# A change to a kernel

A Trainium2 kernel in Tile. Each change is traced through the code before it is run; then its result is given, and at the end why.

## The inputs

From the reference program:

~~~python
D_MODEL = 2048
BATCH = 1
SEQ = 256
DEPTH = 2
HEAD_DIM = 128
N_HEADS_NA = 6
N_HEADS_DIL = 6
N_HEADS_MEM = 4
W_NA = N_HEADS_NA * HEAD_DIM
W_DIL = N_HEADS_DIL * HEAD_DIM
W_MEM = N_HEADS_MEM * HEAD_DIM
MIX_WIDTH = W_NA + W_DIL + W_MEM
IN_SPLITS = (W_NA,) * 4 + (W_DIL,) * 4 + (W_MEM,) * 2
IN_COLS = sum(IN_SPLITS)
N_MEM = 256
GRID_W = 64
NA_WIN_ROWS = 8
NA_WIN_COLS = 16
NA_QCOL_BLOCK = 16
NA_KCOL_BLOCK = 32
DIL_CONFIGS = ((128, 1), (512, 4), (2048, 16))
ROPE_THETA = 10000.0
EPS = 1e-6
NEG = -1e30
SCALE = HEAD_DIM ** -0.5
DEPTH_2 = 1
CHUNK = 64
Q_BLOCK = 128
SSM_WIDTH = 1024
SSM_GROUP = 16
SSM_GROUPS = SSM_WIDTH // SSM_GROUP
SSM_STATE = 64
ATTN_WIDTH = 1024
N_HEADS = 8
HEAD_DIM_2 = ATTN_WIDTH // N_HEADS // 2
V_DIM = 2 * HEAD_DIM_2
IN_WIDTH = SSM_WIDTH + 3 * ATTN_WIDTH + 2 * D_MODEL
_FF_RAW = -(-8 * D_MODEL // 3)
D_FF = -(-_FF_RAW // 256) * 256
N_BUCKETS = 32
MAX_DISTANCE = 128
RMS_EPS = 1e-6
SUBLN_EPS = 1e-5
_drawn_inputs = setup_inputs
def setup_inputs(seed=0):
    out = dict(first_inputs(seed))
    for name, value in second_inputs(seed + 1).items():
        if name != "x":
            out[name + "_2"] = value
    return out
def setup_inputs(seed=0):
    import zlib
    import numpy as np
    out = dict(_drawn_inputs(seed))
    spreads = {}
    factors = {'norm_g': 8.0,
     'na_rpb': 8.0,
     'mem_norm_g': 8.0,
     'norm1_w_2': 3.316,
     'lam_re_2': 64.0,
     'lam_im_2': 40.84,
     'log_step_2': 41.456,
     'ssm_b_re_2': 57.08,
     'ssm_b_im_2': 56.408,
     'ssm_c_re_2': 57.84,
     'ssm_c_im_2': 57.168,
     'b_glu_2': 31.977,
     'q_norm_w_2': 6.792,
     'k_norm_w_2': 6.297,
     'lambda_q1_2': 52.485,
     'lambda_k1_2': 22.852,
     'subln_w_2': 7.052,
     'norm2_w_2': 4.179,
     'lambda_q2_2': 8.0,
     'lambda_k2_2': 8.0}
    for name, (base, spread) in spreads.items():
        noise = np.random.default_rng([zlib.crc32(name.encode()), seed]).standard_normal(out[name].shape)
        drawn = base * np.exp(spread * noise) if base else spread * noise
        out[name] = __import__('jax').numpy.asarray(drawn.astype(out[name].dtype))
    for name, factor in factors.items():
        out[name] = (out[name] * factor).astype(out[name].dtype)
    return out
~~~

## The kernel

This version passes the check below. Parts that the changes do not touch are left out, as marked.

~~~python
import math
from collections import deque
from contextlib import ExitStack
import numpy as np
import concourse.bass as bass
import concourse.tile as tile
from concourse import mybir
from concourse.masks import make_identity
F32 = mybir.dt.float32
F32R = mybir.dt.float32r
AF = mybir.ActivationFunctionType
ALU = mybir.AluOpType
AX = mybir.AxisListType
PSUM = bass.MemoryType.PSUM
DRAM = bass.MemoryType.DRAM
T = 256
D = 2048
EPS = 1e-6
# ... lines 19 to 24 left out
GELU_C = math.sqrt(2.0 / math.pi)
# ... lines 26 to 28 left out
AHEAD = 3
WBUFS = 5
HALVES = ((0, 6), (6, 11))
# ... lines 32 to 50 stand in the diff
            self.step()
class Split:
    def __init__(self, pool, n, tag):
        self.hi = [pool.tile([128, 4, T], F32R, tag=f"{tag}h{i}", name=f"{tag}h{i}") for i in range(n)]
        self.lo = [pool.tile([128, 4, T], F32R, tag=f"{tag}l{i}", name=f"{tag}l{i}") for i in range(n)]
        self.ready = [0] * n
    def fresh(self):
        self.ready = [0] * len(self.ready)
class Stream:
    def __init__(self, nc, plan, wpool, spool):
        self.nc, self.wpool, self.spool = nc, wpool, spool
        self.src = [(w, j) for w in plan for j in range(w.shape[0])]
        self.loaded = deque()
        self.nload = 0
        self.nsplit = 0
        self.pieces = {}
    def load(self, upto):
        while self.nload < min(upto, len(self.src)):
            src, j = self.src[self.nload]
            w = self.wpool.tile([128, 2, 512], F32, tag="w", name="w")
            self.nc.sync.dma_start(out=w, in_=src[j])
            self.loaded.append(w)
            self.nload += 1
    def split(self, upto):
        nc = self.nc
        while self.nsplit < min(upto, len(self.src)):
            self.load(self.nsplit + WBUFS)
            w = self.loaded.popleft()
            hi = self.spool.tile([128, 2, 512], F32R, tag="whi", name="whi")
            lo = self.spool.tile([128, 2, 512], F32R, tag="wlo", name="wlo")
            nc.scalar.copy(hi, w)
# ... lines 82 to 84 left out
def build(tc, nc, A, out, upto=99):
    ctx = ExitStack()
    with ctx:
        ctx.enter_context(tc.manual_schedule())
        _build(ctx, tc, nc, A, out, upto)
def _build(ctx, tc, nc, A, out, upto):
    pool = lambda name, bufs=1, **k: ctx.enter_context(tc.tile_pool(name=name, bufs=bufs, **k))
# ... lines 92 to 97 left out
    stg_p = pool("stg", 4)
    head_p = pool("head", 2)
    sm_p = pool("small", 6)
    bias_p = pool("bias", 2)
    scratch = pool("scratch", 1, space=DRAM)
    bg = Bg(2)
# ... lines 104 to 110 stand in the diff
    VMG = vec[:, 32:48]
    VN1 = vec[:, 48:64]
    VN2 = vec[:, 64:80]
    wqk = const.tile([128, 1], F32, name="wqk")
    nc.vector.tensor_tensor(out=wqk, in0=vec[:, 80:81], in1=vec[:, 81:82], op=ALU.mult)
    nc.vector.tensor_scalar(out=wqk, in0=wqk, scalar1=0.125, scalar2=None, op0=ALU.mult)
    sub8 = const.tile([128, 1], F32, name="sub8")
    nc.vector.tensor_scalar(out=sub8, in0=vec[:, 82:83], scalar1=0.8, scalar2=None, op0=ALU.mult)
    plan = [A["w_mem"][l, c] for l in range(2) for c in range(2)]
    for l in range(2):
        plan += [A["w_in1"][l, c] for c in range(14)]
        plan += [A["w_out1"][l, c] for c in range(4)]
    w2, wp, wa = A["w_in2"], A["w_ps"], A["w_pa"]
    plan += [w2[c] for c in range(10)] + [A["w_glu"][c] for c in range(2)] + [wp[0], wa[0]]
    for j in range(1, 4):
        plan += [w2[8 + 2 * j], w2[9 + 2 * j], wp[j], wa[j]]
    plan += [A["w_out2"][c] for c in range(4)]
    for a, b in HALVES:
        for c in range(a, b):
            plan += [A["w_gate"][c], A["w_up"][c]]
        plan += [A["w_down"][c, 2 * a:2 * b] for c in range(4)]
    st = Stream(nc, plan, wpool, spool)
    pos = [0]
    def att(shape):
        p = att_ps.tile([128, 512], F32, tag="att", name="att")
        n = int(np.prod(shape))
        names = " ".join("abc"[: len(shape)])
        if len(shape) == 1:
            return p[:, 0:n]
        return p[:, 0:n].rearrange(f"p ({names}) -> p {names}", **dict(zip("abc", shape)))
    def linear(src, evac, nk=None):
        ng = nk or len(src.hi)
        ps = lin_ps.tile([128, 2, 512], F32, tag="lin", name="lin")
        nkt = 4 * ng
        for kt in range(nkt):
            g = kt // 4
            if kt % 4 == 0:
                bg.until(lambda: src.ready[g] >= 4)
            i = pos[0] // 2
            st.split(i + 1 + AHEAD)
            hi, lo = st.pieces[i]
            j = pos[0] % 2
            for th in range(2):
                xh = src.hi[g][:, kt % 4, th * 128:(th + 1) * 128]
                xl = src.lo[g][:, kt % 4, th * 128:(th + 1) * 128]
                o = ps[:, th, :]
                nc.tensor.matmul(o, xh, hi[:, j, :], start=(kt == 0), stop=False)
                nc.tensor.matmul(o, xh, lo[:, j, :], start=False, stop=False)
                nc.tensor.matmul(o, xl, hi[:, j, :], start=False, stop=(kt == nkt - 1))
            pos[0] += 1
            if j == 1:
                del st.pieces[i]
            if kt == nkt - 1:
                evac(ps)
            bg.step()
    def to_split(src, dst, kts, scale):
        ps = att([2, 256])
# ... lines 168 to 180 left out
        else:
            for k in range(2):
                s = scale[:, kts + k:kts + k + 1]
                nc.scalar.activation(hi[:, k, :], ps[:, k, :], AF.Copy, scale=s)
                nc.vector.scalar_tensor_tensor(out=lo[:, k, :], in0=ps[:, k, :], scalar=s, in1=hi[:, k, :].bitcast(F32), op0=ALU.mult, op1=ALU.subtract)
        dst.ready[g] += 2
# ... lines 187 to 189 left out
    def sumsq(src, ss, c):
        for th in range(2):
            junk = head_p.tile([128, 512], F32, tag="junk", name="junk")
            nc.scalar.activation(junk, src[:, th, :], AF.Square, accum_out=ss[:, th, c:c + 1])
    def prep(src, c, dst, scale, ss):
        if ss is not None:
            sumsq(src, ss, c)
            yield
        for h in range(2):
            yield from to_split(blocks(src, 2 * h), dst, 4 * c + 2 * h, scale)
    def rstd_of(ss, rs, n, eps):
        m = sm_p.tile([128, 2], F32, tag="ms", name="ms")
        nc.vector.reduce_sum(out=m, in_=ss, axis=AX.X)
        nc.vector.tensor_scalar(out=m, in0=m, scalar1=1.0 / n, scalar2=eps, op0=ALU.mult, op1=ALU.add)
        nc.gpsimd.tensor_tensor(out=rs, in0=m, in1=mhalf[:, 0:2], op=ALU.pow)
    x = [res.tile([128, 2, 512], F32, name=f"x{c}") for c in range(4)]
    hT = Split(res, 4, "hT")
    ss = res.tile([128, 2, 4], F32, name="ss")
    rs = res.tile([128, 2], F32, name="rs")
    rsh = res.tile([128, 2], F32, name="rsh")
    rsf = res.tile([128, 2], F32, name="rsf")
    ssf = res.tile([128, 2, 4], F32, name="ssf")
    a4 = res.tile([128, 2, 2, 32], F32, name="a4")
    def rstd_task(ss, eps=EPS):
        rstd_of(ss, rs, D, eps)
        nc.gpsimd.tensor_scalar(out=rsh, in0=rs, scalar1=0.5, scalar2=None, op0=ALU.mult)
    b1 = ExitStack()
    p1 = b1.enter_context(tc.tile_pool(name="b1", bufs=1))
    yT = Split(p1, 4, "yT")
    mkT = [p1.tile([128, 4, 256], F32, name=f"mkT{l}") for l in range(2)]
# ... lines 220 to 240 stand in the diff
        nc.vector.tensor_tensor(out=x[c][:, 1, :], in0=x[c][:, 1, :], in1=fg, op=ALU.mult)
        yield
        yield from prep(x[c], c, hT, VN1, ss)
        if c == 3:
            rstd_of(ssf, rsf, D, EPS)
            m = sm_p.tile([128, 2], F32, tag="ms", name="ms1")
            nc.vector.reduce_sum(out=m, in_=ss, axis=AX.X)
            nc.vector.tensor_tensor(out=m, in0=m, in1=rsf, op=ALU.mult)
            nc.vector.tensor_tensor(out=m, in0=m, in1=rsf, op=ALU.mult)
            nc.vector.tensor_scalar(out=m, in0=m, scalar1=1.0 / D, scalar2=EPS, op0=ALU.mult, op1=ALU.add)
            nc.gpsimd.tensor_tensor(out=rs, in0=m, in1=mhalf[:, 0:2], op=ALU.pow)
            nc.gpsimd.tensor_tensor(out=rs, in0=rs, in1=rsf, op=ALU.mult)
# ... lines 253 to 265 stand in the diff
    def mk_task(l, t):
        for h in range(0, 4, 2):
            ps = att([2, 256])
            for k in range(2):
                for th in range(2):
                    nc.tensor.transpose(ps[:, k, th * 128:(th + 1) * 128], t[:, th, (h + k) * 128:(h + k + 1) * 128], idn)
            yield
            nc.scalar.copy(mkT[l][:, h:h + 2, :], ps)
# ... lines 274 to 282 stand in the diff
            t = stage()
            scaled(t, ps, rsm)
            bg.add(mk_task(l, t))
# ... lines 286 to 305 stand in the diff
            nc.tensor.transpose(ps[:, 0, th * 128:(th + 1) * 128], qs[:, th, :], idn)
        if kT is None:
            for th in range(2):
                nc.tensor.transpose(ps[:, 1, th * 128:(th + 1) * 128], ks[:, th, :], idn)
        yield
        if kT is None:
            nc.scalar.activation(qk, ps, AF.Copy, scale=SCALE ** 0.5)
            kT = qk[:, 1, :]
        else:
            nc.scalar.activation(qk[:, 0, :], ps[:, 0, :], AF.Copy, scale=SCALE)
        yield
        ps = att([2, 256])
        for th in range(2):
            nc.tensor.matmul(ps[:, th, :], qk[:, 0, th * 128:(th + 1) * 128], kT, start=True, stop=True)
        yield
        s = head_p.tile([128, 2, 256], F32, tag="s", name="s")
        mx = sm_p.tile([128, 2], F32, tag="mx", name="mx")
        sm = sm_p.tile([128, 2], F32, tag="sm", name="sm")
        if b is not None:
            for th in range(2):
                nc.vector.tensor_tensor_reduce(
                    out=s[:, th, :], in0=ps[:, th, :], in1=b[:, th, :], scale=-1.0, scalar=3e38,
                    op0=ALU.add, op1=ALU.min, accum_out=mx[:, th:th + 1])
            for th in range(2):
                nc.scalar.activation(s[:, th, :], s[:, th, :], AF.Exp, bias=mx[:, th:th + 1], scale=-1.0, accum_out=sm[:, th:th + 1])
        else:
            nc.vector.tensor_reduce(out=mx, in_=ps, axis=AX.X, op=ALU.max, negate=True)
            for th in range(2):
                nc.scalar.activation(s[:, th, :], ps[:, th, :], AF.Exp, bias=mx[:, th:th + 1], scale=1.0, accum_out=sm[:, th:th + 1])
        yield
        yield
        ps = att([2, 256])
        for kt in range(2):
            for th in range(2):
                nc.tensor.transpose(ps[:, kt, th * 128:(th + 1) * 128], s[:, th, kt * 128:(kt + 1) * 128], idn)
# ... lines 341 to 345 left out
        ps = att([2, 128])
        for th in range(2):
# ... lines 348 to 355 left out
        for th in range(2):
            tt = t[:, th, 0:w].rearrange("p (u d) -> p u d", d=64)
            t1 = head_p.tile([128, 512], F32, tag="junk", name="rt1")
            t2 = head_p.tile([128, 512], F32, tag="rt", name="rt2")
# ... lines 360 to 369 left out
    for l in range(2):
        S = {}
        O = {}
        def ev_stage(key, nrope=0):
            def ev(ps):
                t = stage()
                S[key] = [t, 0]
                scaled(t, ps, rs)
                if nrope:
                    bg.add(rope(t, nrope))
# ... lines 380 to 406 left out
        def ev_gate(g, kg):
            def ev(ps):
                bg.until(lambda: not glive[0])
                glive[0] = 1
                gt = g_p.tile([128, 2, 512], F32, tag="gt", name="gt")
                for th in range(2):
                    nc.scalar.activation(gt[:, th, :], ps[:, th, :], AF.Tanh, scale=rsh[:, th:th + 1])
                for th in range(2):
                    nc.vector.scalar_tensor_tensor(out=gt[:, th, :], in0=gt[:, th, :], scalar=1.0, in1=ps[:, th, :], op0=ALU.add, op1=ALU.mult)
                bg.add(gate_task(g, kg, gt))
# ... lines 417 to 427 left out
        for g in range(3):
            nr = [HEADS1[4 * g][0] == "dl", HEADS1[4 * g + 2][0] == "dl"]
            linear(hT, ev_stage(f"A{g}", 4 * nr[0]))
            def ev_b(ps):
                ev_stage(f"B{g}", 2 * nr[1])(ps)
                new_o(g)
                S[f"A{g}"].append(2)
                S[f"B{g}"].append(3)
                for i in range(2):
                    a = unit(f"A{g}", 2 * i), unit(f"A{g}", 2 * i + 1), unit(f"B{g}", 2 + i)
                    bias = A["nab"][l, HEADS1[4 * g + i][1]] if HEADS1[4 * g + i][0] == "na" else A["dlb"]
                    bg.add(attend(*a, O[g][0][:, :, i * 128:(i + 1) * 128], bias, None,
                                  lambda g=g: (use(f"A{g}", f"B{g}")(), cnt(g))))
            def ev_c(ps):
                ev_stage(f"C{g}", 2 * nr[1])(ps)
                S[f"C{g}"].append(2)
                for i in range(2, 4):
                    kq = f"B{g}" if i == 2 else f"C{g}"
                    a = unit(kq, 0), unit(kq, 1), unit(f"C{g}", i)
                    bias = A["nab"][l, HEADS1[4 * g + i][1]] if HEADS1[4 * g + i][0] == "na" else A["dlb"]
                    keys = ("B", "C") if i == 2 else ("C",)
                    bg.add(attend(*a, O[g][0][:, :, i * 128:(i + 1) * 128], bias, None,
                                  lambda g=g, keys=keys: (use(*[k + str(g) for k in keys])(), cnt(g))))
            linear(hT, ev_b)
            linear(hT, ev_c)
            linear(hT, ev_gate(*((("M", 0), (0, 1), (1, 2))[g])))
        linear(hT, ev_gate(2, 3))
        hT.fresh()
        def ev_out(c):
            def ev(ps):
                nc.vector.tensor_add(x[c], x[c], ps)
                if l == 0:
                    bg.add(prep(x[c], c, hT, VNG[1], ss))
                    if c == 3:
                        bg.add(iter_task(lambda: rstd_task(ss)))
                else:
                    bg.add(between(c))
            return ev
# ... lines 466 to 472 stand in the diff
            nc.sync.dma_start(out=out[:, :, c * 512:(c + 1) * 512], in_=x[c])
        return
    right = ExitStack()
    oy_p = right.enter_context(tc.tile_pool(name="oy", bufs=1, side="right"))
    OA = [oy_p.tile([128, 2, 512], F32, name=f"oa{g}") for g in range(2)]
    UY = [oy_p.tile([128, 512], F32, name=f"uy{q}") for q in range(4)]
    lamv = oy_p.tile([128, 4, 64], F32, name="lamv")
    nlam = res.tile([128, 1], F32, name="nlam")
# ... lines 481 to 489 stand in the diff
            j = head_p.tile([128, 64], F32, tag="junk", name="lj")
            nc.vector.tensor_tensor(out=j, in0=lamv[:, 2 * i, :], in1=lamv[:, 2 * i + 1, :], op=ALU.mult)
            nc.vector.reduce_sum(out=e[:, i:i + 1], in_=j, axis=AX.X)
        nc.scalar.activation(e, e, AF.Exp)
        nc.vector.tensor_tensor(out=nlam, in0=e[:, 1:2], in1=e[:, 0:1], op=ALU.subtract)
        nc.vector.tensor_scalar(out=nlam, in0=nlam, scalar1=-LAMBDA_INIT, scalar2=None, op0=ALU.add)
    def ev_u(c):
# ... lines 497 to 503 stand in the diff
            u = UY[2 * c + q].rearrange("p (b k) -> p b k", k=64)
            for th in range(2):
# ... lines 506 to 524 stand in the diff
                for b in range(8):
                    nc.tensor.matmul(ps[:, b, :], cur[r][:, b, :], u[:, b, :], start=True, stop=True)
                    if b == 3:
# ... lines 528 to 570 stand in the diff
            j = head_p.tile([128, 512], F32, tag="junk", name="qj")
            nc.scalar.activation(j[:, 0:w], t[:, th, 0:w], AF.Square)
            r = sm_p.tile([128, 8], F32, tag="qr", name="qr")
            nc.vector.reduce_sum(out=r[:, 0:2 * n], in_=j[:, 0:w].rearrange("p (u d) -> p u d", d=64), axis=AX.X)
            yield
            nc.gpsimd.tensor_scalar(out=r[:, 0:2 * n], in0=r[:, 0:2 * n], scalar1=1.0 / 64, scalar2=EPS, op0=ALU.mult, op1=ALU.add)
            nc.gpsimd.tensor_tensor(out=r[:, 0:2 * n], in0=r[:, 0:2 * n], in1=mhalf[:, 0:2 * n], op=ALU.pow)
            yield
            tt = t[:, th, 0:w].rearrange("p (u d) -> p u d", d=64)
            nc.vector.tensor_tensor(out=tt, in0=tt, in1=r[:, 0:2 * n].rearrange("p (u o) -> p u o", o=1).to_broadcast([128, 2 * n, 64]), op=ALU.mult)
# ... lines 581 to 587 stand in the diff
            for th in range(2):
                nc.tensor.transpose(ps[:, i, th * 128:(th + 1) * 128], a[:, th, :], idn)
# ... lines 590 to 608 stand in the diff
            for th in range(2):
                nc.scalar.activation(e[m][:, th, :], e[m][:, th, :], AF.Exp, bias=mx[:, m, th:th + 1], scale=-1.0, accum_out=sm[:, m, th:th + 1])
# ... lines 611 to 614 left out
        for th in range(2):
# ... lines 616 to 618 left out
        ps = att([2, 256])
        for kt in range(2):
            for th in range(2):
                nc.tensor.transpose(ps[:, kt, th * 128:(th + 1) * 128], e[0][:, th, kt * 128:(kt + 1) * 128], idn)
        yield
        pT = head_p.tile([128, 2, 256], F32, tag="pT", name="pT")
        nc.scalar.copy(pT, ps)
        yield
        ps = att([2, 128])
        for th in range(2):
            for kt in range(2):
                nc.tensor.matmul(ps[:, th, :], pT[:, kt, th * 128:(th + 1) * 128], v[:, kt, :], start=(kt == 0), stop=(kt == 1))
        yield
        for th in range(2):
# ... lines 633 to 636 left out
        for th in range(2):
            j = head_p.tile([128, 128], F32, tag="junk", name="oj")
            nc.scalar.activation(j, o[:, th, :], AF.Square, scale=2.0 ** -32, accum_out=q[:, 0, th:th + 1])
        yield
        nc.gpsimd.tensor_scalar(out=q[:, 1, :], in0=q[:, 0, :], scalar1=2.0 ** 64, scalar2=None, op0=ALU.is_lt)
        nc.gpsimd.tensor_scalar(out=q[:, 0, :], in0=q[:, 0, :], scalar1=2.0 ** 64, scalar2=2.0 ** 57, op0=ALU.min, op1=ALU.mult)
# ... lines 643 to 649 stand in the diff
    S2 = {}
    def ev_qkv(key, n, uses):
        def ev(ps):
            t = stage()
            S2[key] = [t, uses]
            scaled(t, ps, rs)
            bg.add(qknorm(t, n))
        return ev
    hdone = [0, 0]
    def add_heads(g, which):
        places = {0: ("A", 0, "B", 2), 1: ("A", 2, "B", 3), 2: ("B", 0, "C", 2), 3: ("C", 0, "C", 3)}
        def u(key, i):
            return S2[f"{key}{g}"][0][:, :, i * 128:(i + 1) * 128]
        for i in which:
            a, n, b, m = places[i]
            def free(keys={a, b}):
                for k in keys:
                    e = S2[f"{k}{g}"]
                    e[1] -= 1
                    if e[1] == 0:
# ... lines 670 to 690 stand in the diff
    ysT = Split(t_p, 2, "ysT")
    yaT = Split(t_p, 2, "yaT")
    y2 = [t.rearrange("p (t w) -> p t w", t=2) for t in UY]
    def ys_task(scale):
        for q in range(4):
            yield from to_split(blocks(y2[q], 0), ysT, 2 * q, scale)
    def ya_task(g):
        while hdone[g] < 4:
# ... lines 699 to 716 stand in the diff
                nc.scalar.activation(z, z, AF.Tanh, scale=0.5)
                for q in range(2):
                    y = y2[2 * c + q][:, th, :]
# ... lines 720 to 726 stand in the diff
    linear(ysT, ev_glu(0))
    linear(ysT, ev_glu(1))
    ysT.fresh()
    bg.add(ys_task(0.25))
    mT = None
    def m_task(j, a, b):
# ... lines 733 to 735 left out
        live[0] -= 1
        for h in range(2):
            yield from to_split(blocks(a, 2 * h), mT, 4 * j + 2 * h, 0.5)
        live[0] -= 1
    def ev_mix(key, j=None):
        def ev(ps):
            t = gates[key]
            for th in range(2):
                nc.vector.scalar_tensor_tensor(out=t[:, th, :], in0=t[:, th, :], scalar=1.0, in1=ps[:, th, :], op0=ALU.add, op1=ALU.mult)
        return ev
    for j in range(4):
        if j:
            linear(hT, ev_sig("s"))
            linear(hT, ev_sig("a"))
# ... lines 750 to 756 stand in the diff
            mT = Split(m_p, 4, "mT")
        bg.add(m_task(j, gates["s"], gates["a"]))
    hT.fresh()
    r2h = res.tile([128, 2], F32, name="r2h")
    def rstd2():
        rstd_task(ss)
        nc.gpsimd.tensor_tensor(out=r2h, in0=rs, in1=rsh, op=ALU.mult)
    def ev_out2(c):
        def ev(ps):
            for th in range(2):
                nc.vector.scalar_tensor_tensor(out=x[c][:, th, :], in0=x[c][:, th, :], scalar=rsf[:, th:th + 1], in1=ps[:, th, :], op0=ALU.mult, op1=ALU.add)
            bg.add(prep(x[c], c, hT, VN2, ss))
            if c == 3:
                bg.add(iter_task(rstd2))
# ... lines 771 to 777 stand in the diff
    aT = Split(act_p, 6, "aT")
    ff = [None]
    def ev_ffg(ps):
        t = stage()
        for th in range(2):
            nc.scalar.activation(t[:, th, :], ps[:, th, :], AF.Tanh, scale=rsh[:, th:th + 1])
        for th in range(2):
            nc.vector.scalar_tensor_tensor(out=t[:, th, :], in0=t[:, th, :], scalar=1.0, in1=ps[:, th, :], op0=ALU.add, op1=ALU.mult)
        ff[0] = t
    def ff_task(t, i):
        for h in range(2):
            yield from to_split(blocks(t, 2 * h), aT, 4 * i + 2 * h, None)
        live[0] -= 1
    def ev_ffu(i):
        def ev(ps):
            t = ff[0]
            for th in range(2):
                nc.vector.scalar_tensor_tensor(out=t[:, th, :], in0=t[:, th, :], scalar=r2h[:, th:th + 1], in1=ps[:, th, :], op0=ALU.mult, op1=ALU.mult)
            bg.add(ff_task(t, i))
        return ev
    def ev_down(c, last):
        def ev(ps):
            for th in range(2):
                nc.vector.tensor_add(x[c][:, th, :], x[c][:, th, :], ps[:, th, :])
                if last:
                    nc.sync.dma_start(out=out[:, th, c * 512:(c + 1) * 512], in_=x[c][:, th, :])
        return ev
    for a, b in HALVES:
        for i in range(b - a):
            linear(hT, ev_ffg)
            linear(hT, ev_ffu(i))
        for c in range(4):
# ... lines 810 to 816 stand in the diff
        raw_p = stack.enter_context(tc.tile_pool(name="praw", bufs=2, side="right"))
        mul = lambda o, a, b: nc.gpsimd.tensor_tensor(out=o, in0=a, in1=b, op=ALU.mult)
        add = lambda o, a, b: nc.vector.tensor_tensor(out=o, in0=a, in1=b, op=ALU.add)
        sub = lambda o, a, b: nc.vector.tensor_tensor(out=o, in0=a, in1=b, op=ALU.subtract)
        par = p.tile([128, 3, 32], F32, name="spar")
        dsk = p.tile([32, 32], F32, name="dsk")
        pr = p.tile([128, 32, 4], F32, name="pr")
        pi = p.tile([128, 32, 4], F32, name="pi")
# ... lines 825 to 832 stand in the diff
                    W[n] = p.tile([128, 32], F32, name="sw_" + n)
                return W[n]
# ... lines 835 to 837 left out
            li = par[:, 1, :]
            nc.scalar.activation(w("dt"), par[:, 2, :], AF.Exp)
            ts1(w("lr"), par[:, 0, :], -1e-4, ALU.min)
# ... lines 841 to 885 left out
            nc.gpsimd.tensor_copy(a4[:, 0, 0, :], pr[:, :, 3])
            nc.gpsimd.tensor_copy(a4[:, 1, 1, :], pr[:, :, 3])
            nc.gpsimd.tensor_copy(a4[:, 1, 0, :], pi[:, :, 3])
            ts1(a4[:, 0, 1, :], pi[:, :, 3], -1.0, ALU.mult)
# ... lines 890 to 905 stand in the diff
            def cmul(out, ar, ai, br, bi, neg, n):
                v1 = t1[:, 0:4 * n * 32].rearrange("p (b t c) -> p b t c", b=4, c=32)
# ... lines 908 to 913 stand in the diff
            f_r = bc(fr[:, s].rearrange("p (b t c) -> p b t c", t=1, c=1), 1)
# ... lines 915 to 937 stand in the diff
                    nc.tensor.transpose(ps[:, b, :], X[r][:, b].rearrange("p t c -> p (t c)"), idn)
# ... lines 939 to 963 stand in the diff
def iter_task(f):
    f()
# ... lines 966 to 968 left out
    th, p = j // 128, j % 128
# ... lines 970 to 977 left out
def cols_in1():
# ... lines 979 to 986 left out
    def gates(g):
        return [c(3, HEADS1[4 * g + i]) for i in range(4)]
    for g in range(3):
# ... lines 990 to 993 left out
        out += gates(g - 1) if g else [np.arange(mg, mg + 512)]
    out += gates(2)
# ... lines 996 to 1019 left out
def layout(inp):
# ... lines 1021 to 1033 left out
    dr = np.clip(r[None, :] - r[:, None] + 7, 0, 14)
# ... lines 1035 to 1093 left out
~~~

## The check

Each version is built for the chip and then run in the instruction-level simulator with its race detector on. The run must end, and the outputs must be finite and agree with the reference within bounds. A version can fail by a data race, a semaphore race, a deadlock, NaN or inf, wrong values, a read of memory that it has not written, or a refusal by the build. The simulator fills memory that was never written with NaN and refuses most reads of bytes that still belong to an earlier tile. Tile gives a tile its slot at its first write; tiles of one tag take their slots in the order in which the code first writes them, while other ready work may be reordered; a deadlock over slots is found when the kernel is built.

## Change 1, to the kernel above

~~~diff
--- before.py
+++ after.py
@@ -32,19 +32,26 @@
 class Bg:
     def __init__(self, width):
         self.width = width
+        self.now = 0
         self.wait = deque()
         self.live = []
-    def add(self, gen):
-        self.wait.append(gen)
-    def step(self, n=1):
-        for _ in range(n):
-            while len(self.live) < self.width and self.wait:
-                self.live.append(self.wait.popleft())
-            for g in list(self.live):
+    def add(self, gen, now=False):
+        if now:
+            self.live.append([self.now, gen, 0])
+        else:
+            self.wait.append(gen)
+    def idle(self):
+        return not self.live and not self.wait
+    def step(self):
+        self.now += 1
+        while self.wait and sum(t[2] for t in self.live) < self.width:
+            self.live.append([self.now, self.wait.popleft(), 1])
+        for t in list(self.live):
+            if t[0] <= self.now:
                 try:
-                    next(g)
+                    t[0] = self.now + (next(t[1]) or 1)
                 except StopIteration:
-                    self.live.remove(g)
+                    self.live.remove(t)
     def until(self, cond):
         while not cond():
             assert self.live or self.wait
@@ -104,7 +111,7 @@
     idn = const.tile([128, 128], F32, name="idn")
     make_identity(nc, idn)
     vec = const.tile([128, A["vecs"].shape[1]], F32, name="vec")
-    nc.gpsimd.dma_start(out=vec, in_=A["vecs"])
+    nc.scalar.dma_start(out=vec, in_=A["vecs"])
     mhalf = const.tile([128, 16], F32, name="mhalf")
     nc.vector.memset(mhalf, -0.5)
     VNG = [vec[:, 0:16], vec[:, 16:32]]
@@ -220,21 +227,26 @@
     mv = [p1.tile([128, 2, 512], F32, name=f"mv{l}") for l in range(2)]
     ssm_ = p1.tile([128, 2, 4], F32, name="ssm_")
     rsm = p1.tile([128, 2], F32, name="rsm")
-    st.load(1)
-    mem = []
+    live, olive, glive = [0], [0], [0]
+    def stage(n=512):
+        bg.until(lambda: live[0] < 4)
+        live[0] += 1
+        return stg_p.tile([128, 2, n], F32, tag="stg", name="stg")
+    def release():
+        live[0] -= 1
+    mem = [stage() for c in range(4)]
     for c in range(4):
-        t = stg_p.tile([128, 2, 512], F32, tag="stg", name="mem")
-        nc.gpsimd.dma_start(out=t, in_=A["mem"][c])
-        mem.append(t)
-    for c in range(4):
-        nc.gpsimd.dma_start(out=x[c], in_=A["x"][c])
-    for c in range(4):
-        bg.add(prep(mem[c], c, yT, VMG, ssm_))
-    bg.until(lambda: yT.ready[3] >= 4)
-    rstd_of(ssm_, rsm, D, EPS)
+        nc.scalar.dma_start(out=mem[c], in_=A["mem"][c])
+        st.load(c + 1)
+    def mem_task():
+        for c in range(4):
+            yield from prep(mem[c], c, yT, VMG, ssm_)
+            release()
+        rstd_of(ssm_, rsm, D, EPS)
+    bg.add(mem_task())
     def between(c):
         fg = bias_p.tile([128, 512], F32, tag="bias", name="fg")
-        nc.gpsimd.dma_start(out=fg, in_=A["final_g"][:, c * 512:(c + 1) * 512])
+        nc.sync.dma_start(out=fg, in_=A["final_g"][:, c * 512:(c + 1) * 512])
         sumsq(x[c], ssf, c)
         yield
         nc.gpsimd.tensor_tensor(out=x[c][:, 0, :], in0=x[c][:, 0, :], in1=fg, op=ALU.mult)
@@ -253,13 +265,11 @@
             nc.gpsimd.tensor_scalar(out=rsh, in0=rs, scalar1=0.5, scalar2=None, op0=ALU.mult)
     def prep_all(src, dst, scale, task):
         for c in range(4):
+            nc.scalar.dma_start(out=x[c], in_=A["x"][c])
+        yield 8
+        for c in range(4):
             yield from prep(src[c], c, dst, scale, ss)
         task()
-    live, olive, glive = [0], [0], [0]
-    def stage(n=512):
-        bg.until(lambda: live[0] < 4)
-        live[0] += 1
-        return stg_p.tile([128, 2, n], F32, tag="stg", name="stg")
     def scaled(dst, ps, r):
         nc.scalar.activation(dst[:, 0, :], ps[:, 0, :], AF.Copy, scale=r[:, 0:1])
         nc.vector.tensor_scalar(out=dst[:, 1, :], in0=ps[:, 1, :], scalar1=r[:, 1:2], scalar2=None, op0=ALU.mult)
@@ -274,9 +284,10 @@
             yield
         live[0] -= 1
     prep_pool = ExitStack()
-    par = ssm_params(nc, tc, prep_pool, A, bg, scratch, head_p, att, idn, a4)
-    bg.add(prep_all(x, hT, VNG[0], lambda: rstd_task(ss)))
-    for t in par.tasks:
+    par = ssm_params(nc, tc, prep_pool, A, bg, scratch, head_p, att, idn, a4, stage, release)
+    bg.add(par.tasks[0], now=True)
+    bg.add(prep_all(x, hT, VNG[0], lambda: rstd_task(ss)), now=True)
+    for t in par.tasks[1:]:
         bg.add(t)
     for l in range(2):
         def ev_mk(ps):
@@ -286,20 +297,20 @@
         linear(yT, ev_mk)
         linear(yT, lambda ps: scaled(mv[l], ps, rsm))
     yT.fresh()
-    bg.until(lambda: not bg.live and not bg.wait)
+    bg.until(bg.idle)
     prep_pool.close()
     o_p = b1.enter_context(tc.tile_pool(name="o", bufs=2))
     g_p = b1.enter_context(tc.tile_pool(name="gt", bufs=1))
     p1 = b1.enter_context(tc.tile_pool(name="b1b", bufs=1))
     cos = p1.tile([128, 2, 64], F32, name="cos")
     sin = p1.tile([128, 2, 128], F32, name="sin")
-    nc.gpsimd.dma_start(out=cos, in_=A["cos"])
-    nc.gpsimd.dma_start(out=sin, in_=A["sin"])
+    nc.sync.dma_start(out=cos, in_=A["cos"])
+    nc.sync.dma_start(out=sin, in_=A["sin"])
     def attend(qs, ks, v, o, bias, kT, free):
         b = None
         if bias is not None:
             b = bias_p.tile([128, 2, 256], F32, tag="bias", name="bias")
-            nc.gpsimd.dma_start(out=b, in_=bias)
+            nc.sync.dma_start(out=b, in_=bias)
         qk = head_p.tile([128, 2, 256], F32, tag="qk", name="qk")
         ps = att([2, 256])
         for th in range(2):
@@ -466,7 +477,7 @@
         for c in range(4):
             linear(yT, ev_out(c))
         yT.fresh()
-    bg.until(lambda: not bg.live and not bg.wait)
+    bg.until(bg.idle)
     b1.close()
     if upto == 1:
         for c in range(4):
@@ -481,9 +492,10 @@
     left = ExitStack()
     ssm_p = left.enter_context(tc.tile_pool(name="ssm", bufs=1))
     par_p = left.enter_context(tc.tile_pool(name="par", bufs=4))
+    gelu_p = left.enter_context(tc.tile_pool(name="gelu", bufs=2))
     scan_p = left.enter_context(tc.tile_pool(name="scan", bufs=3))
     V = ssm_p.tile([128, 2, 32, 64], F32, name="V")
-    nc.gpsimd.dma_start(out=lamv, in_=A["lams"])
+    nc.sync.dma_start(out=lamv, in_=A["lams"])
     def lam_task():
         e = sm_p.tile([128, 2], F32, tag="lam", name="lam")
         for i in range(2):
@@ -497,7 +509,7 @@
         def ev(ps):
             t = stage()
             scaled(t, ps, rs)
-            bg.add(u_task(c, t))
+            bg.add(u_task(c, t), now=True)
         return ev
     def u_task(c, t):
         for q in range(2):
@@ -506,19 +518,18 @@
                 nc.vector.transpose(out=u[:, :, th * 32:(th + 1) * 32], in_=t[:, th, q * 256:(q + 1) * 256].rearrange("p (b i) -> p b i", i=32))
             yield
         live[0] -= 1
-    def ssm_task():
-        nc.gpsimd.memset(V[:, :, :, 0:1], 0.0)
-        def loads(q, kinds):
-            tiles = []
-            for k in kinds:
-                t = par_p.tile([128, 8, 128], F32, tag="par", name="par")
-                nc.gpsimd.dma_start(out=t, in_=par.dram[k][q])
-                tiles.append(t)
-            return tiles
-        nxt = loads(0, ("br", "bi"))
-        for q in range(4):
-            cur = nxt
-            nxt = loads(q + 1, ("br", "bi")) if q < 3 else None
+    def loads(q, kinds):
+        tiles = []
+        for k in kinds:
+            t = par_p.tile([128, 8, 128], F32, tag="par", name="par")
+            nc.sync.dma_start(out=t, in_=par.dram[k][q])
+            tiles.append(t)
+        return tiles
+    def drive(c):
+        nxt = loads(2 * c, ("br", "bi"))
+        yield 4
+        for q in (2 * c, 2 * c + 1):
+            cur, nxt = nxt, loads(2 * c + 1, ("br", "bi")) if q % 2 == 0 else None
             u = UY[q].rearrange("p (b k) -> p b k", k=64)
             for r in range(2):
                 ps = att([8, 64])
@@ -528,43 +539,50 @@
                         yield
                 yield
                 nc.scalar.copy(V[:, r, 8 * q:8 * q + 8, 1:64], ps[:, :, 0:63])
-        yield
-        nxt = loads(0, ("k", "dr"))
+        sdone[0] += 1
+    def scan():
+        nc.gpsimd.memset(V[:, :, :, 0:1], 0.0)
+        while sdone[0] < 2:
+            yield
         for k in range(1, 63):
             t = scan_p.tile([128, 2, 2, 32], F32, tag="scan", name="scan")
             s = V[:, :, :, k].rearrange("p (o s) b -> p o s b", o=1).to_broadcast([128, 2, 2, 32])
-            nc.vector.tensor_tensor(out=t, in0=s, in1=a4, op=ALU.mult)
-            nc.vector.tensor_tensor(out=V[:, :, :, k + 1], in0=V[:, :, :, k + 1], in1=t[:, :, 0, :], op=ALU.add)
-            nc.vector.tensor_tensor(out=V[:, :, :, k + 1], in0=V[:, :, :, k + 1], in1=t[:, :, 1, :], op=ALU.add)
-            if k % 2 == 0:
+            nc.gpsimd.tensor_tensor(out=t, in0=s, in1=a4, op=ALU.mult)
+            nc.gpsimd.tensor_tensor(out=V[:, :, :, k + 1], in0=V[:, :, :, k + 1], in1=t[:, :, 0, :], op=ALU.add)
+            nc.gpsimd.tensor_tensor(out=V[:, :, :, k + 1], in0=V[:, :, :, k + 1], in1=t[:, :, 1, :], op=ALU.add)
+            if k == 60:
+                bg.add(emit_y(0, loads(0, ("k", "dr"))), now=True)
+            yield
+    def emit_y(q, now):
+        kk, dr = now
+        di, = loads(q, ("di",))
+        yield 4
+        u = UY[q].rearrange("p (b k) -> p b k", k=64)
+        ps = att([8, 64])
+        for b in range(8):
+            nc.tensor.matmul(ps[:, b, :], kk[:, b, :], u[:, b, :], start=True, stop=False)
+            nc.tensor.matmul(ps[:, b, :], dr[:, b, :], V[:, 0, 8 * q + b, :], start=False, stop=False)
+            nc.tensor.matmul(ps[:, b, :], di[:, b, :], V[:, 1, 8 * q + b, :], start=False, stop=True)
+            if b % 3 == 2:
                 yield
-        for q in range(4):
-            kk, dr = nxt
-            di, = loads(q, ("di",))
-            u = UY[q].rearrange("p (b k) -> p b k", k=64)
-            ps = att([8, 64])
-            for b in range(8):
-                nc.tensor.matmul(ps[:, b, :], kk[:, b, :], u[:, b, :], start=True, stop=False)
-                nc.tensor.matmul(ps[:, b, :], dr[:, b, :], V[:, 0, 8 * q + b, :], start=False, stop=False)
-                nc.tensor.matmul(ps[:, b, :], di[:, b, :], V[:, 1, 8 * q + b, :], start=False, stop=True)
-                if b % 3 == 2:
-                    yield
-            yield
-            nxt = loads(q + 1, ("k", "dr")) if q < 3 else None
-            y = ps.rearrange("p a b -> p (a b)")
-            w = head_p.tile([128, 512], F32, tag="junk", name="gw")
-            nc.scalar.activation(w, y, AF.Square)
-            nc.vector.tensor_scalar(out=w, in0=w, scalar1=0.044715, scalar2=1.0, op0=ALU.mult, op1=ALU.add)
-            nc.vector.tensor_tensor(out=w, in0=w, in1=y, op=ALU.mult)
-            yield
-            nc.scalar.activation(w, w, AF.Tanh, scale=GELU_C)
-            nc.vector.scalar_tensor_tensor(out=w, in0=w, scalar=1.0, in1=y, op0=ALU.add, op1=ALU.mult)
-            yield
-            g = w.rearrange("p (b k) -> p b k", k=64)
-            o = UY[q].rearrange("p (t b i) -> p t b i", t=2, i=32)
-            for th in range(2):
-                nc.vector.transpose(out=o[:, th], in_=g[:, :, th * 32:(th + 1) * 32])
-            yield
+        if q < 3:
+            bg.add(emit_y(q + 1, loads(q + 1, ("k", "dr"))), now=True)
+        yield
+        y = ps.rearrange("p a b -> p (a b)")
+        w = gelu_p.tile([128, 512], F32, tag="gw", name="gw")
+        nc.scalar.activation(w, y, AF.Square)
+        nc.vector.tensor_scalar(out=w, in0=w, scalar1=0.044715, scalar2=1.0, op0=ALU.mult, op1=ALU.add)
+        nc.vector.tensor_tensor(out=w, in0=w, in1=y, op=ALU.mult)
+        yield 2
+        nc.scalar.activation(w, w, AF.Tanh, scale=GELU_C)
+        nc.vector.scalar_tensor_tensor(out=w, in0=w, scalar=1.0, in1=y, op0=ALU.add, op1=ALU.mult)
+        yield
+        g = w.rearrange("p (b k) -> p b k", k=64)
+        o = UY[q].rearrange("p (t b i) -> p t b i", t=2, i=32)
+        for th in range(2):
+            nc.vector.transpose(out=o[:, th], in_=g[:, :, th * 32:(th + 1) * 32])
+        sdone[0] += 1
+        yield
     def qknorm(t, n):
         w = n * 128
         for th in range(2):
@@ -581,7 +599,7 @@
             yield
     def diff_head(qs, ks, v, o, h, free):
         b = bias_p.tile([128, 2, 256], F32, tag="bias", name="rb")
-        nc.gpsimd.dma_start(out=b, in_=A["relb"][h])
+        nc.sync.dma_start(out=b, in_=A["relb"][h])
         qk = head_p.tile([128, 2, 256], F32, tag="qk", name="qk")
         ps = att([2, 256])
         for i, a in enumerate((qs, ks)):
@@ -590,19 +608,18 @@
         yield
         nc.scalar.activation(qk[:, 0, :], ps[:, 0, :], AF.Copy, scale=wqk)
         nc.vector.tensor_copy(qk[:, 1, :], ps[:, 1, :])
-        yield
-        pss = [att([2, 256]) for _ in range(2)]
-        for th in range(2):
-            for m in range(2):
-                nc.tensor.matmul(pss[m][:, th, :], qk[64 * m:64 * m + 64, 0, th * 128:(th + 1) * 128], qk[64 * m:64 * m + 64, 1, :], start=True, stop=True)
         yield
         e = [head_p.tile([128, 2, 256], F32, tag=t, name="e" + t) for t in ("s", "rt")]
         mx = sm_p.tile([128, 2, 2], F32, tag="mx", name="mx")
         sm = sm_p.tile([128, 2, 2], F32, tag="sm", name="sm")
         for m in range(2):
+            ps = att([2, 256])
+            for th in range(2):
+                nc.tensor.matmul(ps[:, th, :], qk[64 * m:64 * m + 64, 0, th * 128:(th + 1) * 128], qk[64 * m:64 * m + 64, 1, :], start=True, stop=True)
+            yield
             for th in range(2):
                 nc.vector.tensor_tensor_reduce(
-                    out=e[m][:, th, :], in0=pss[m][:, th, :], in1=b[:, th, :], scale=-1.0, scalar=3e38,
+                    out=e[m][:, th, :], in0=ps[:, th, :], in1=b[:, th, :], scale=-1.0, scalar=3e38,
                     op0=ALU.add, op1=ALU.min, accum_out=mx[:, m, th:th + 1])
         yield
         for m in range(2):
@@ -643,7 +660,7 @@
         nc.gpsimd.tensor_scalar(out=q[:, 0, :], in0=q[:, 0, :], scalar1=1e-5, scalar2=None, op0=ALU.add)
         nc.gpsimd.tensor_tensor(out=q[:, 0, :], in0=q[:, 0, :], in1=mhalf[:, 0:2], op=ALU.pow)
         nc.gpsimd.tensor_tensor(out=q[:, 0, :], in0=q[:, 0, :], in1=q[:, 1, :], op=ALU.mult)
-        yield
+        yield 2
         nc.vector.tensor_tensor(out=o, in0=o, in1=q[:, 0, :].rearrange("p (t o) -> p t o", o=1).to_broadcast([128, 2, 128]), op=ALU.mult)
         free()
         yield
@@ -670,21 +687,29 @@
                         live[0] -= 1
                 hdone[g] += 1
             bg.add(diff_head(u(a, n), u(a, n + 1), u(b, m), OA[g][:, :, i * 128:(i + 1) * 128], 4 * g + i, free))
+    gates = {}
+    def ev_sig(key):
+        def ev(ps):
+            t = stage()
+            for th in range(2):
+                nc.scalar.activation(t[:, th, :], ps[:, th, :], AF.Tanh, scale=rsh[:, th:th + 1])
+            gates[key] = t
+        return ev
     lam_task()
+    sdone = [0]
     linear(hT, ev_u(0))
+    bg.add(drive(0), now=True)
     linear(hT, ev_u(1))
-    sdone = [0]
-    def ssm_all():
-        yield from ssm_task()
-        sdone[0] = 1
-    bg.add(ssm_all())
+    bg.add(drive(1), now=True)
+    bg.add(scan(), now=True)
     for g in range(2):
         linear(hT, ev_qkv(f"A{g}", 4, 2))
         linear(hT, ev_qkv(f"B{g}", 2, 3))
         add_heads(g, (0, 1))
         linear(hT, ev_qkv(f"C{g}", 2, 2))
         add_heads(g, (2, 3))
-    bg.until(lambda: sdone[0])
+    linear(hT, ev_sig("s"))
+    bg.until(lambda: sdone[0] == 6)
     left.close()
     left = ExitStack()
     t_p = left.enter_context(tc.tile_pool(name="t2", bufs=1))
@@ -699,18 +724,10 @@
             yield
         for h in range(2):
             yield from to_split(blocks(OA[g], 2 * h), yaT, 4 * g + 2 * h, sub8)
-    gates = {}
-    def ev_sig(key):
-        def ev(ps):
-            t = stage()
-            for th in range(2):
-                nc.scalar.activation(t[:, th, :], ps[:, th, :], AF.Tanh, scale=rsh[:, th:th + 1])
-            gates[key] = t
-        return ev
     def ev_glu(c):
         def ev(ps):
             bgl = bias_p.tile([128, 512], F32, tag="bias", name="bgl")
-            nc.gpsimd.dma_start(out=bgl, in_=A["b_glu"][:, c * 512:(c + 1) * 512])
+            nc.sync.dma_start(out=bgl, in_=A["b_glu"][:, c * 512:(c + 1) * 512])
             for th in range(2):
                 z = head_p.tile([128, 512], F32, tag="rt", name="gz")
                 nc.vector.tensor_tensor(out=z, in0=ps[:, th, :], in1=bgl, op=ALU.add)
@@ -720,7 +737,6 @@
                     nc.vector.scalar_tensor_tensor(out=y, in0=z[:, q * 256:(q + 1) * 256], scalar=1.0, in1=y, op0=ALU.add, op1=ALU.mult)
         return ev
     bg.add(ys_task(0.5))
-    linear(hT, ev_sig("s"))
     bg.add(ya_task(0))
     linear(hT, ev_sig("a"))
     bg.add(ya_task(1))
@@ -750,7 +766,7 @@
         linear(ysT, ev_mix("s"))
         linear(yaT, ev_mix("a"))
         if j == 0:
-            bg.until(lambda: not bg.live and not bg.wait)
+            bg.until(bg.idle)
             right.close()
             right = ExitStack()
             m_p = right.enter_context(tc.tile_pool(name="mT", bufs=1, side="right"))
@@ -771,7 +787,7 @@
         return ev
     for c in range(4):
         linear(mT, ev_out2(c))
-    bg.until(lambda: hT.ready[3] >= 4 and not bg.live and not bg.wait)
+    bg.until(bg.idle)
     left.close()
     right.close()
     act_p = ctx.enter_context(tc.tile_pool(name="act", bufs=1))
@@ -810,7 +826,7 @@
             linear(aT, ev_down(c, b == 11), nk=b - a)
         aT.fresh()
 class ssm_params:
-    def __init__(self, nc, tc, stack, A, bg, scratch, head_p, att, idn, a4):
+    def __init__(self, nc, tc, stack, A, bg, scratch, head_p, att, idn, a4, stage, release):
         self.dram = {k: [scratch.tile([128, 8, 128], F32, name=f"{k}{q}") for q in range(4)]
                      for k in ("br", "bi", "dr", "di", "k")}
         p = stack.enter_context(tc.tile_pool(name="prep", bufs=1, side="right"))
@@ -825,8 +841,8 @@
         fr = p.tile([128, 32], F32, name="fr")
         fi = p.tile([128, 32], F32, name="fi")
         def small():
-            nc.gpsimd.dma_start(out=par, in_=A["s_par"])
-            nc.gpsimd.dma_start(out=dsk, in_=A["s_d"])
+            nc.sync.dma_start(out=par, in_=A["s_par"])
+            nc.sync.dma_start(out=dsk, in_=A["s_d"])
             W = {}
             def w(n):
                 if n not in W:
@@ -890,16 +906,15 @@
             self.small = True
             yield
         def part(e):
-            while not self.small:
-                yield
             q, z = e // 2, 4 * (e % 2)
             s = slice(4 * e, 4 * e + 4)
             braw = raw_p.tile([128, 2, 4, 32], F32, tag="braw", name="braw")
-            nc.gpsimd.dma_start(out=braw, in_=A["s_b"][e])
-            ca = [raw_p.tile([128, 4, 5, 32], F32, tag=f"ca{r}", name=f"ca{r}", bufs=1) for r in range(2)]
+            nc.sync.dma_start(out=braw, in_=A["s_b"][e])
             craw = raw_p.tile([128, 2, 4, 32], F32, tag="craw", name="craw")
-            nc.gpsimd.dma_start(out=craw, in_=A["s_c"][e])
-            yield
+            nc.sync.dma_start(out=craw, in_=A["s_c"][e])
+            yield 3
+            while not self.small:
+                yield
             t1 = head_p.tile([128, 512], F32, tag="rt", name="t1")
             t2 = head_p.tile([128, 512], F32, tag="s", name="t2")
             X = [head_p.tile([128, 4, 4, 32], F32, tag=t, name="X" + t) for t in ("qk", "pT")]
@@ -908,6 +923,7 @@
                 v2 = t2[:, 0:4 * n * 32].rearrange("p (b t c) -> p b t c", b=4, c=32)
                 mul(v1, ar, br)
                 nc.vector.tensor_tensor(out=v2, in0=ai, in1=bi, op=ALU.mult)
+                yield 2 if n > 1 else 1
                 (sub if neg else add)(out, v1, v2)
             def bc(a, n):
                 return a.to_broadcast([128, 4, n, 32])
@@ -915,23 +931,21 @@
             f_i = bc(fi[:, s].rearrange("p (b t c) -> p b t c", t=1, c=1), 1)
             b_r = braw[:, 0].rearrange("p b (t c) -> p b t c", t=1)
             b_i = braw[:, 1].rearrange("p b (t c) -> p b t c", t=1)
-            cmul(X[0][:, :, 3:4, :], f_r, f_i, b_r, b_i, True, 1)
-            cmul(X[1][:, :, 3:4, :], f_r, f_i, b_i, b_r, False, 1)
+            yield from cmul(X[0][:, :, 3:4, :], f_r, f_i, b_r, b_i, True, 1)
+            yield from cmul(X[1][:, :, 3:4, :], f_r, f_i, b_i, b_r, False, 1)
+            nc.vector.tensor_scalar(out=craw[:, 1], in0=craw[:, 1], scalar1=-1.0, scalar2=None, op0=ALU.mult)
             yield
             P = [t[:, s, 2::-1].rearrange("p b (t o) -> p b t o", o=1).to_broadcast([128, 4, 3, 32]) for t in (pr, pi)]
             bb = [bc(x[:, :, 3:4, :], 3) for x in X]
-            cmul(X[0][:, :, 0:3, :], P[0], P[1], bb[0], bb[1], True, 3)
-            cmul(X[1][:, :, 0:3, :], P[0], P[1], bb[1], bb[0], False, 3)
-            yield
-            nc.gpsimd.tensor_copy(ca[0][:, :, 0, :], craw[:, 0])
-            nc.vector.tensor_scalar(out=ca[1][:, :, 0, :], in0=craw[:, 1], scalar1=-1.0, scalar2=None, op0=ALU.mult)
+            yield from cmul(X[0][:, :, 0:3, :], P[0], P[1], bb[0], bb[1], True, 3)
+            yield from cmul(X[1][:, :, 0:3, :], P[0], P[1], bb[1], bb[0], False, 3)
+            ca_ = stage()
+            ca = [ca_[:, r, :].rearrange("p (b t c) -> p b t c", b=4, c=32) for r in range(2)]
             P = [t[:, s, :].rearrange("p b (t o) -> p b t o", o=1).to_broadcast([128, 4, 4, 32]) for t in (pr, pi)]
-            c_ = [bc(x[:, :, 0:1, :], 4) for x in ca]
-            cmul(ca[0][:, :, 1:5, :], P[0], P[1], c_[0], c_[1], False, 4)
-            cmul(ca[1][:, :, 1:5, :], P[0], P[1], c_[1], c_[0], True, 4)
-            yield
-            for r, k in ((0, "dr"), (1, "di")):
-                nc.gpsimd.dma_start(out=self.dram[k][q][:, z:z + 4, :], in_=ca[r][:, :, 1:5, :].rearrange("p b t c -> p b (t c)"))
+            c_ = [bc(craw[:, r].rearrange("p b (t c) -> p b t c", t=1), 4) for r in range(2)]
+            yield from cmul(ca[0], P[0], P[1], c_[0], c_[1], False, 4)
+            yield from cmul(ca[1], P[0], P[1], c_[1], c_[0], True, 4)
+            yield
             for r, k in ((0, "br"), (1, "bi")):
                 ps = att([4, 128])
                 for b in range(4):
@@ -939,25 +953,31 @@
                 yield
                 bt = head_p.tile([128, 4, 128], F32, tag="junk", name="bt")
                 nc.scalar.copy(bt, ps)
-                nc.gpsimd.dma_start(out=self.dram[k][q][:, z:z + 4, :], in_=bt)
+                nc.scalar.dma_start(out=self.dram[k][q][:, z:z + 4, :], in_=bt)
                 yield
+            for r, k in ((0, "dr"), (1, "di")):
+                nc.scalar.dma_start(out=self.dram[k][q][:, z:z + 4, :], in_=ca[r].rearrange("p b t c -> p b (t c)"))
             ps = att([4, 128])
             for b in range(4):
-                for r in range(2):
-                    nc.tensor.matmul(ps[0:32, b, :], X[r][:, b, 3, :], ca[r][:, b, 0:4, :].rearrange("p t c -> p (t c)"), start=(r == 0), stop=(r == 1))
+                for n, rhs in ((0, craw), (1, ca)):
+                    for r in range(2):
+                        m = rhs[:, r, b, :] if n == 0 else rhs[r][:, b, 0:3, :].rearrange("p t c -> p (t c)")
+                        nc.tensor.matmul(ps[0:32, b, 32:128] if n else ps[0:32, b, 0:32], X[r][:, b, 3, :], m, start=(r == 0), stop=(r == 1))
+            release()
             yield
             kt = head_p.tile([128, 4, 128], F32, tag="junk", name="kt")
             nc.gpsimd.memset(kt, 0.0)
-            nc.scalar.copy(kt[0:32], ps[0:32])
             dd = t1[0:32, 0:128].rearrange("p (b c) -> p b c", c=32)
             nc.vector.tensor_tensor(out=dd, in0=dsk[:, s].rearrange("p (b o) -> p b o", o=1).to_broadcast([32, 4, 32]),
                                     in1=idn[0:32, 0:32].rearrange("p (o c) -> p o c", o=1).to_broadcast([32, 4, 32]), op=ALU.mult)
+            yield
+            nc.scalar.copy(kt[0:32], ps[0:32])
             nc.vector.tensor_tensor(out=kt[0:32, :, 0:32], in0=kt[0:32, :, 0:32], in1=dd, op=ALU.add)
             yield
             for t in range(1, 4):
                 nc.vector.tensor_copy(kt[32 * t:32 * t + 32, :, 32 * t:128], kt[0:32, :, 0:128 - 32 * t])
-            yield
-            nc.gpsimd.dma_start(out=self.dram["k"][q][:, z:z + 4, :], in_=kt)
+            yield 2
+            nc.scalar.dma_start(out=self.dram["k"][q][:, z:z + 4, :], in_=kt)
             yield
         self.small = False
         self.tasks = [small()] + [part(e) for e in range(8)]
~~~

### Trace

1. Hunks in order.
- `Bg`: entries become `[due, gen, weight]`. `now=True` tasks carry weight 0, and a yielded number is a delay in steps.
- `vec` DMA moves to the scalar queue.
- `stage` moves up and `release` is new. The memory tiles take four `stg` slots, `mem_task` becomes background work, and `final_g` moves to sync.
- `prep_all` loads `x` and yields 8.
- `ssm_params` receives `stage, release`. `small` and `prep_all` are added with `now=True`.
- `cos`, `sin`, biases, `lams`, `b_glu` and `par` loads move to sync. Idle tests become `bg.idle`.
- `ssm_task` splits into `drive`, `scan` and `emit_y`, with a new pool `gelu` and the scan on gpsimd.
- `diff_head` holds one score bank at a time. `ev_sig("s")` moves before `left.close()`.
- `part`: `ca` lives in a `stg` tile, column block 0 of the kernel product reads `craw`, and its stores go to the scalar queue.

2. `Bg.step`. `for t in list(self.live)` copies the list, so a task added during a step first runs in the next one. `t[0] = self.now + (next(t[1]) or 1)` turns None into 1. `until` still steps while anything is live. `idle` is the old test under a name, and in the last use it implies that the preps into `hT` have ended. Nothing fails here.

3. Can a generator re-enter itself? `part` calls `stage()`, which runs `bg.until(lambda: live[0] < 4)`. If four were live, `step` would run inside `step` and could call `next` on a running generator. After `mem = [stage() ...]` the count is 4.
- At step 1 the live list is small, prep_all, mem_task, part(0).
- part(0) delays: 3, then 1, 1, 1, 2, 2, so `ca_ = stage()` comes at step 11 at the earliest, later if `small` is slow.
- mem_task: sumsq at step 1, two `to_split` from step 2, first `release()` at step 2+2Y, with Y the yields of `to_split`. Its body is partly left out. Transposes, one yield and an evacuation suggest Y near 2, hence step 6. Any Y up to 4 is in time, as mem_task precedes part(0) in the list.

part(1) needs mem_task's weight, so it starts with all memory tiles released. Later `mk_task` entries wait in the FIFO behind the parts and hold two tiles. With one other part that makes 3 when a part asks, and 3 < 4. The nested step is not reached on the printed lines.

4. Is `rsm` written before `scaled(t, ps, rsm)`? `linear(yT, ev_mk)` passes kt=12 once `ready[3] >= 4`. Then `bg.step()` runs after kt 12, 13 and 14, before `evac` at kt=15. mem_task needs only to leave its last `to_split`, then runs `release()` and `rstd_of`. One trailing yield costs one step. The write is traced first.

5. `head` slots, two per tag. Parts hold `rt`, `s`, `qk` and `pT` across yields; at most two parts run, so two of each. For `junk`, `kt` is held from its memset to its store. Two parts in that stretch together with a `sumsq` from `prep_all` would block ACT behind its own later DMA. part(1) starts after mem_task's length M and reaches `kt` about 20 steps later. `prep_all` starts at step 9 and issues its last sumsq near 9 + 0.75 M. That lies before M + 20 for every M, so the third holder never appears. `bt` is allocated, copied and handed to its DMA in one step.

6. Values in `part`. Before, `ca[.., 0]` held `craw[0]` and `-craw[1]`, and `ca[.., 1:5]` the four products. Now `craw[:, 1]` is negated in place once, before `c_`, and `ca` holds the four products. `ca_[:, r, :]` is 512 wide, 4·4·32, which fits. The old product used t=0..3; now `craw` fills columns 0:32 and `ca[.., 0:3]` fills 32:128. The stores take all four. Same numbers.

PSUM bits: for each b, group n=0 runs r=0, r=1 and closes, then n=1 starts on other columns of that bank. The Trainium skill says `first_mm` clears bits and not data over the bank, and harms only a group still open. None is open, so that worry ends there. `release()` follows the last traced read of `ca`; the dr/di DMAs were traced earlier.

7. `cmul` now yields between products and sum. `t1` and `t2` belong to one part and the calls run in sequence through `yield from`. `dd` uses `t1` only after the last cmul. `kt[0:32]` is copied after the memset, with `ps` still held.

8. `drive`. u_task is added in `evac` and writes `UY[2c]`, then `UY[2c+1]`, on consecutive steps; drive yields 4 first. The expression `cur, nxt = nxt, loads(...) if q % 2 == 0 else None` parses as a pair: trip q=2c loads 2c+1, the odd trip takes it. par slots: 2+2 for drive(0), which ends about 13 steps on. drive(1) is added after another 16-step linear, so its two loads find readers already traced.

9. `scan` and `emit_y`. The scan waits for `sdone` 2, so all of V[..,1:64] is written; the memset wrote column 0. First trip k=1 writes column 2; last k=62 writes 63. At k=60, step s, `emit_y(0)` is added; at s+1 it loads `di`, and its matmuls come at s+5. k=61 and 62 run at s+1 and s+2, so columns 62 and 63 precede the matmuls. par: k, dr, di make three; the next pair is loaded after the matmuls are traced. For `ps`, task q ends its reads three steps after adding q+1, whose bank opens five after. `gelu` with two buffers is enough. gpsimd operands are all SBUF. `sdone` ends at 2+4=6, matching `== 6`, and nothing touches the left pools after that increment.

10. Two weighted slots are now free of the SSM task. Can a head run before its `qknorm`? Queue per group: qkA, qkB, h0, h1, qkC, h2, h3. Head 0 and 1 take q, k from A and v from B units 2, 3, which `qknorm(t, 2)` leaves alone. qkA starts no later than qkB with equal step counts, so h0 starts after qkA. h3 needs qkC: it enters when qkC or its neighbour ends, and h2 starts no earlier than qkC and takes more steps than qkC's about six. The order holds.

11. Other slots. `ev_glu` takes tag `rt` and `bias`; `ysT` is ready only once ys_task ran, when at most one head remains, leaving one slot of each. `att` peaks: two heads with one bank each plus a drive or emit_y, against four for two heads before; the buffer count is left out. `ev_sig("s")` keeps its place in the weight plan, and its `stage` waits from the main line, where heads release.

12. Space: the ssm phase gains 4 KiB, to about 33.5+4 beside 17 on the right, 54.5. The later phase with ysT, yaT and mT needs 64 and fits already. DMAs on sync and scalar are plain; element types look float32, though the DRAM declarations are left out.

13. Forecast: no fault stands. The riskiest new access is `ca_ = stage()` inside a generator, closed by `release()` in mem_task running several steps earlier; the hidden yields of `to_split` are the remaining doubt. A pass is expected.

Verdict before the run: it passes the check (chance of passing: 82 in 100).

### Result

The version passed the check.

## Why change 1 passed

A near version deadlocked:

~~~text
DeadlockException: Deadlock detected!
Tile t1_785 (needed by I-789, InstTensorTensor from kernel.py::833) is waiting for a slot of tag 'rt' of pool 'head' (bufs=2); all of that tag's slots are held by t1_486, t1_632.
Tile w_834 (needed by I-835, InstDMACopy from kernel.py::75) is waiting for a slot of tag 'w' (without tag= or offset=, a tile's tag is its name) of pool 'w' (bufs=5); all of that tag's slots are held by w_654, w_686, w_724, w_754, w_806.
If the tiles on a line above must be live at the same time, raise bufs= for their tag or give some of them another tag.
  line 1108, in kernel: with tile.TileContext(nc) as tc:
~~~

From that version to this one (the hunks that bear on the fault; 6 others are left out):

~~~diff
--- before.py
+++ after.py
@@ -36,12 +36,15 @@
         self.wait = deque()
         self.live = []
-    def add(self, gen):
-        self.wait.append(gen)
+    def add(self, gen, now=False):
+        if now:
+            self.live.append([self.now, gen, 0])
+        else:
+            self.wait.append(gen)
     def idle(self):
         return not self.live and not self.wait
     def step(self):
         self.now += 1
-        while len(self.live) < self.width and self.wait:
-            self.live.append([self.now, self.wait.popleft()])
+        while self.wait and sum(t[2] for t in self.live) < self.width:
+            self.live.append([self.now, self.wait.popleft(), 1])
         for t in list(self.live):
             if t[0] <= self.now:
@@ -283,7 +286,6 @@
     prep_pool = ExitStack()
     par = ssm_params(nc, tc, prep_pool, A, bg, scratch, head_p, att, idn, a4, stage, release)
-    bg.width = 3
-    bg.add(par.tasks[0])
-    bg.add(prep_all(x, hT, VNG[0], lambda: rstd_task(ss)))
+    bg.add(par.tasks[0], now=True)
+    bg.add(prep_all(x, hT, VNG[0], lambda: rstd_task(ss)), now=True)
     for t in par.tasks[1:]:
         bg.add(t)
~~~

It holds because at most two `part` generators are ever live. Each `part` takes one `t1` (tag `rt`) and one `t2`, two `X` tiles, and keeps `t1` until the add that reads `dd = t1[0:32, 0:128]` late in its body. The message gives `rt` of pool `head` two slots, so three overlapping parts cannot fit.

The line that keeps this right is `while self.wait and sum(t[2] for t in self.live) < self.width`, with `bg = Bg(2)`. `small` and `prep_all` enter with `now=True` and weight 0, and only weighted tasks, the parts among them, fill the two places.

The near version instead set `bg.width = 3` and admitted by `len(self.live) < self.width`. That made room for `small` and `prep_all`, but once they ended, a freed place could go to a third part. Its message shows this: `t1_785` waits while `t1_486` and `t1_632` hold both slots, and each part makes exactly one `t1`. The write that waits is likely the `mul` into `t1`; the older parts' later instructions, on which their release depends, are likely queued behind it. The second line, `w_834` with all five `w` slots held, is likely the weight stream stalled in consequence. The rule (a tile waits until a slot of its tag is free) and the two holders come from the message; the count of live parts comes from the code.

On a chip. No chip run of this version is shown, and a pass in the simulator leaves that open.

The trace in hindsight. The forecast was right. Step 5 decided it with "at most two parts run, so two of each", though it did not quote the admission line or `Bg(2)`.

Step 3's "part(1) needs mem_task's weight" is unproved: part(0)'s end would also free a place. Counted from step 1, part(0) ends at step 26 if `small` is ready, and mem_task at 5+8Y, so the claim needs Y of 2 or less. Y comes from left-out lines of `to_split`, as do step 5's M and the order in step 4. Step 11's `att` count also rests on left-out lines; step 10's "about six" does not, since `qknorm` is printed in full and yields three times for each of two `th`.

The pass settles that no slot deadlock, nested `next` or unwritten `rsm` occurred in this build.

To carry over. When a background scheduler's width or admission test changes, count how many copies of one generator can be live after the other tasks end, and compare that with the slots of each tag it holds across yields.
